# A change to a kernel

A Trainium2 kernel in raw Bass. Each change is traced through the code before it is run; then its result is given, and at the end why.

## The inputs

From the reference program:

~~~python
D_MODEL = 1024
BATCH = 1
SEQ = 1024
DEPTH = 1
SSM_WIDTH = D_MODEL // 2
SSM_GROUP = 16
SSM_GROUPS = SSM_WIDTH // SSM_GROUP
SSM_STATE = 64
N_HEADS = 8
HEAD_DIM = 64
ATTN_WIDTH = N_HEADS * HEAD_DIM
KV_DIM = HEAD_DIM
IDX_HEADS = 4
IDX_DIM = 64
INDEX_TOPK = 256
Q_BLOCK = 128
N_BRANCH = 2
D_FF = -(-8 * D_MODEL // (3 * 256)) * 256
RMS_EPS = 1e-6
DT_MIN = 1e-3
DT_MAX = 1e-1
IN_SIZES = (SSM_WIDTH, ATTN_WIDTH, KV_DIM, KV_DIM, IDX_HEADS * IDX_DIM, IDX_DIM, IDX_HEADS, N_BRANCH * D_MODEL)
IN_COLS = sum(IN_SIZES)
IN_SPLITS = tuple(int(s) for s in np.cumsum(IN_SIZES)[:-1])
DEPTH_2 = 2
SSD_HEAD_DIM = 64
SSD_WIDTH = D_MODEL
SSD_HEADS = SSD_WIDTH // SSD_HEAD_DIM
SSD_GROUPS = 4
SSD_STATE = 128
SSD_CONV = 4
SSD_CHUNK = 128
SSD_CONV_CH = SSD_WIDTH + 2 * SSD_GROUPS * SSD_STATE
DA_QK_DIM = 64
DA_V_DIM = 128
DA_HEADS = D_MODEL // DA_V_DIM
DA_QK_WIDTH = DA_HEADS * 2 * DA_QK_DIM
DA_WIDTH = DA_HEADS * DA_V_DIM
REL_BUCKETS = 32
REL_MAX_DIST = 128
def setup_inputs(seed=0):
    out = dict(first_inputs(seed))
    for name, value in second_inputs(seed + 1).items():
        if name != "x":
            out[name + "_2"] = value
    return out
def setup_inputs(seed=0):
    import zlib
    import numpy as np
    out = dict(_drawn_inputs(seed))
    spreads = {}
    factors = {'norm1_g': 3.127,
     'A_re': 8.0,
     'B_re': 3.105,
     'B_im': 3.172,
     'C_re': 3.15,
     'C_im': 3.205,
     'b_glu': 8.0,
     'q_norm_g': 8.0,
     'k_norm_g': 8.0,
     'idx_k_norm_g': 6.019}
    for name, (base, spread) in spreads.items():
        noise = np.random.default_rng([zlib.crc32(name.encode()), seed]).standard_normal(out[name].shape)
        drawn = base * np.exp(spread * noise) if base else spread * noise
        out[name] = __import__('jax').numpy.asarray(drawn.astype(out[name].dtype))
    for name, factor in factors.items():
        out[name] = (out[name] * factor).astype(out[name].dtype)
    return out
~~~

## The kernel

This version passes the check below. Parts that the changes do not touch are left out, as marked.

~~~python
from contextlib import ExitStack
import numpy as np
import concourse.bass as bass
from concourse import mybir
from concourse.alu_op_type import AluOpType as ALU
F32 = mybir.dt.float32
F32R = mybir.dt.float32r
U32 = mybir.dt.uint32
ACT = mybir.ActivationFunctionType
AX = mybir.AxisListType
P = 128
L = 1024
D = 1024
TT = L // P
KD = D // P
NC = 512
EPS = 1e-6
DMA = 16
# ... lines 19 to 47 left out
    def sem(self, name):
        sem = self.ctx.enter_context(self.nc.semaphore(f"{self.tag}_{name}"))
        self.numbers.append(sem.num)
        return sem
# ... lines 52 to 55 left out
        self.eng, self.sem, self.base, self.n = eng, sem, 0, 0
# ... lines 57 to 64 left out
    def turn(self, r, per):
        self.start, self.per = self.base + self.n, per
        self.base, self.n = self.start + r * per, 0
# ... lines 68 to 119 left out
    def load(self, eng, sem):
        at = 0
        for src in self.loads:
            n = src.shape[1]
            eng.dma_start(self.raw[:, :, at:at + n], src.rearrange("(k p) n -> p k n", p=P)).then_inc(sem, DMA)
            at += n
# ... lines 126 to 136 left out
        ld = [pl.sem(f"x_loaded{t}") for t in range(TT)]
        g_ld = pl.sem("gain_loaded")
# ... lines 139 to 142 left out
        mean = pl.sem("mean_ready")
        root = pl.sem("root_ready")
        inv = pl.sem("inverse_ready")
# ... lines 146 to 240 left out
        self.E = self.wide[:, 0:S_E].rearrange("p (a j c) -> p a j c", a=2, c=S_C)
# ... lines 242 to 251 left out
    def load(self, eng):
        n = 3 * S_J
        eng.dma_start(self.small[:, 0:3, :], self.src[:, 0:n].rearrange("p (a j) -> p a j", a=3)).then_inc(self.loaded, DMA)
        eng.dma_start(self.BC[:, :, :, :], self.src[:, n:].rearrange("p (a j c) -> p a j c", a=4, c=S_CH)).then_inc(self.loaded, DMA)
# ... lines 256 to 278 left out
    N = len(chunks) * G
    at, PW, cB, CP, Wn, E = ss.at, ss.PW, ss.cB, ss.CP, ss.Wn, ss.E
# ... lines 281 to 292 left out
        summed = pl.sem("group_summed")
        moved = pl.sem("group_moved")
# ... lines 295 to 306 left out
                def load(c):
                    seg, col, width = chunks[c]
                    if c >= 2:
                        sp.wait_ge(split, c - 1)
                    sp.dma_start(raw[:, :, :width], seg[0].rearrange("(k p) n -> p k n", p=P)[:, :, col:col + width]).then_inc(w_ld, DMA)
# ... lines 312 to 473 left out
def reduce_tokens(nc, tag, AT, W, res, out, g, turns=None, XT=None, pre=None):
    K = W.shape[0]
    KT = K // P
    N = 2 * KT
# ... lines 478 to 489 left out
        ld = [pl.sem(f"item_loaded{s}") for s in range(2)]
        res_ld = pl.store_sem("residual_loaded")
        g_ld = pl.sem("gain_loaded")
# ... lines 493 to 496 left out
        summed = pl.sem("tile_summed")
        added = pl.sem("tile_added")
        squared = pl.sem("squares_summed")
        mean = pl.sem("mean_ready")
        root = pl.sem("root_ready")
        inv = pl.sem("inverse_ready")
# ... lines 503 to 699 left out
def swiglu_up(nc, tag, XT, Wg, Wu, hT, pre):
    F = Wg.shape[1]
# ... lines 702 to 714 left out
        summed = pl.sem("group_summed")
# ... lines 716 to 779 left out
def merge_branches(nc, tag, ysT, yaT, Ws, Wa, gT, mT):
    KS = 4
    G = 2 * KD
# ... lines 783 to 787 left out
        part = pl.sb("part", [P, 2, 2, NC])
# ... lines 789 to 793 left out
        g_ld = [pl.sem(f"gates_loaded{s}") for s in range(2)]
        first = pl.sem("first_branch_summed")
        summed = pl.sem("group_summed")
# ... lines 797 to 860 left out
A_H, A_D = 8, 64
I_H = 4
# ... lines 863 to 868 left out
def sparse_prepare(nc, tag, p1, gains, F, V, wi, ident, ss, kept):
# ... lines 870 to 872 left out
    with Place(nc, tag) as pl:
# ... lines 874 to 881 left out
        ld = [pl.sem(f"rows_loaded{s}") for s in range(2)]
        g_ld = pl.sem("gains_loaded")
        ones = pl.sem("ones_ready")
        squared = pl.sem("squared")
        mean = pl.sem("mean_ready")
        root = pl.sem("root_ready")
        copied = pl.sem("raw_columns_copied")
        inv = pl.sem("inverse_ready")
# ... lines 890 to 894 left out
        moved = pl.sem("scan_group_moved")
        out_st = [pl.sem(f"scan_stored{b}") for b in range(B)]
        with nc.Block() as block:
# ... lines 898 to 928 left out
            def _(pool):
# ... lines 930 to 933 left out
                for t in range(TT):
# ... lines 935 to 938 left out
                    for q0, n, c in ((0, A_H, 0), (A_H, 1, K0 - Q0), (A_H + 1, 1, KI0 - Q0)):
                        v = row[:, s, c:c + n * A_D].rearrange("p (h d) -> p h d", d=A_D)
                        last = pool.tensor_tensor(sq[:, s, q0:q0 + n, :], v, v, ALU.mult)
                    last.then_inc(squared, 1)
            @block.scalar
            def _(act):
                def move(i):
                    b = i % B
                    act.wait_ge(made, i + 1)
                    if i >= B:
                        act.wait_ge(out_st[b], i // B * DMA)
                    if i % 2 == 0:
                        act.activation(stage[:, b, :], acc[:, b, :], ACT.Copy).then_inc(moved, 1)
                    else:
                        act.activation(stage[0:S_CH, b, :], acc[0:S_CH, b, :], ACT.Copy).then_inc(moved, 1)
                for t in range(TT):
# ... lines 955 to 961 left out
                    act.activation(wi[:, t:t + 1, :], row[:, s, WI0 - Q0:R].unsqueeze(1), ACT.Copy,
                                   scale=I_H ** -0.5 * A_D ** -0.5).then_inc(copied, 1)
# ... lines 964 to 971 left out
            def _(dve):
                link = Link(dve, chain)
                dve.wait_ge(g_ld, 12 * DMA)
                for t in range(TT):
# ... lines 976 to 985 left out
                    for q0, n, c, o in ((0, A_H, 0, 0), (A_H, 1, K0 - Q0, 4), (A_H, 1, K0 - Q0, 4.5),
                                        (A_H + 1, 1, KI0 - Q0, 7), (A_H + 1, 1, KI0 - Q0, 7.5)):
                        dst = xs[:, s, :, :].rearrange("p a b -> p (a b)")[:, int(o * P):int(o * P) + n * A_D]
                        last = dve.tensor_tensor(dst.rearrange("p (h d) -> p h d", d=A_D),
# ... lines 990 to 1029 left out
def masks_and_gates(nc, tag, F, wi, M, XT, Wg, gT, constants):
    FIRST = TOPK // P
    CW, G, B = 2 * P, 4, 4
# ... lines 1033 to 1044 left out
    with Place(nc, tag) as pl:
# ... lines 1046 to 1073 left out
        summed = pl.sem("group_summed")
        moved = pl.sem("group_moved")
# ... lines 1076 to 1078 left out
        def junk(b):
            at = {0: (0, 0), 1: (0, width[0]), 2: (0, width[0] + width[1]), 3: (3, 0), 4: (2, 0), 5: (1, 0)}[b]
            return rel[:, at[0], :].bitcast(mybir.dt.bfloat16)[:, at[1]:at[1] + width[b]]
        with nc.Block() as block:
            @block.sync
            def _(sp):
                def load(c):
                    sp.dma_start(w[:, c % 2, :, :], Wv[:, :, c * CW:(c + 1) * CW]).then_inc(w_ld[c % 2], DMA)
# ... lines 1087 to 1123 left out
            def _(act):
# ... lines 1125 to 1137 left out
                for i in range(ROUNDS):
                    act.wait_ge(probed, i + 1)
                    for b in ON_ACT:
                        act.activation(junk(b), scores(b), ACT.Sign, bias=probe.bitcast(F32)[:, b:b + 1],
                                       accum_out=found[:, b:b + 1]).then_inc(counted, 1)
# ... lines 1143 to 1149 left out
            def _(dve):
# ... lines 1151 to 1164 left out
                for i in range(ROUNDS):
# ... lines 1166 to 1171 left out
                    for b in ON_DVE:
                        link.mark(dve.tensor_scalar(junk(b), scores(b), probe.bitcast(F32)[:, b:b + 1], 0.0, ALU.is_ge, ALU.add,
                                                    accum_out=found[:, b:b + 1]))
# ... lines 1175 to 1185 left out
                def count_above(some):
                    for b in some:
                        link.mark(dve.tensor_scalar(junk(b), scores(b), limit[:, b:b + 1], 0.0, ALU.is_gt, ALU.add,
                                                    accum_out=above[:, b:b + 1]))
# ... lines 1190 to 1235 left out
def attend_and_scan(nc, tag, F, V, M, ident, yT, p1, prm, kept, ysT):
    PAIRS = A_H // 2
    N = 2 * TT
# ... lines 1239 to 1249 left out
    with Place(nc, tag) as pl:
        raw = pl.sb("raw", [P, 2, L])
        X = pl.sb("X", [P, 2, 2, L], F32R)
        K = pl.sb("K", [P, 2, L], F32R)
        S = pl.sb("S", [P, 3, L])
        E = pl.sb("E", [P, 2, L])
        ET = pl.sb("ET", [P, 2, TT, 2, P])
        least = pl.sb("least", [P, 4, 1])
        part = pl.sb("part", [A_D, 2, P])
        yo = pl.sb("yo", [P, L])
        s_wide = pl.sb("s_wide", [P, S_E])
        pS = pl.ps("pS", [P, 2, 2, NC])
        pE = pl.ps("pE", [P, TT, P])
        pO = pl.ps("pO", [P, 2, P])
# ... lines 1264 to 1277 left out
        CP = s_wide[:, :].rearrange("p (j a n) -> p a j n", a=2, n=P)
        t1, t2 = (F[:, r, :].rearrange("p (j c) -> p j c", c=S_C) for r in (5, 6))
        skip_w, m8, bias = F[:, 7, 0:S_W], F[:, 7, S_W:S_W + S_J], F[:, 7, S_W + S_J:S_W + S_J + 4]
# ... lines 1281 to 1287 left out
        expd = pl.sem("exp_done")
        turned = pl.sem("exp_transposed")
        moved = pl.sem("exp_moved")
        summed = pl.sem("values_summed")
        inv = pl.sem("inverse_ready")
# ... lines 1293 to 1313 left out
        gate = pl.sem("mix_gates_ready")
        gated = pl.sem("mix_gated")
        s_st = pl.sem("scan_output_stored")
        with nc.Block() as block:
# ... lines 1318 to 1377 left out
            def _(pe):
                def logits(n):
                    h, qb, a = n // N, n % N // 2, n % 2
                    if n % N == 0:
                        pe.wait_ge(x_split, h + 1)
                    if n >= 2:
                        pe.wait_ge(masked, n - 1)
                    for c in range(0, (qb + 1) * P, NC):
                        k = min(NC, (qb + 1) * P - c)
                        for part in range(2):
                            mm = pe.matmul(pS[:, a, c // NC, 0:k], X[:, h % 2, a, qb * P:(qb + 1) * P], K[:, part, c:c + k],
                                           start=part == 0, stop=part == 1)
                    mm.then_inc(dots, 1)
                def turn(n):
                    qb, a = n % N // 2, n % 2
                    pe.wait_ge(expd, n + 1)
                    if n:
                        pe.wait_ge(moved, n)
                    for c in range(qb + 1):
                        mm = pe.transpose(pE[:, c, :], E[:, a, c * P:(c + 1) * P], ident[:, :])
                    mm.then_inc(turned, 1)
                def values(q):
                    qb = q % TT
                    pe.wait_ge(moved, 2 * q + 2)
                    if q:
                        pe.wait_ge(o_mv, 2 * q)
                    for c in range(qb + 1):
                        mm = pe.matmul(pO[:, :, :].rearrange("p a n -> p (a n)"), V[:, c, :],
                                       ET[:, q % 2, c, :, :].rearrange("p a n -> p (a n)"), start=c == 0, stop=c == qb)
                    mm.then_inc(summed, 1)
# ... lines 1408 to 1606 left out
            def _(act):
# ... lines 1608 to 1612 left out
                def exps(n):
                    qb, a = n % N // 2, n % 2
                    wide = (qb + 1) * P
                    act.wait_ge(masked, n + 1)
                    if n >= 2:
                        act.wait_ge(turned, n - 1)
                    act.activation(E[:, a, 0:wide], S[:, n % 3, 0:wide], ACT.Exp, scale=-1.0, bias=least[:, n % 4, :]).then_inc(expd, 1)
                def move(n):
                    q, qb, a = n // 2, n % N // 2, n % 2
                    act.wait_ge(turned, n + 1)
                    if q >= 2:
                        act.wait_ge(summed, q - 1)
                    act.activation(ET[:, q % 2, 0:qb + 1, a, :], pE[:, 0:qb + 1, :], ACT.Copy).then_inc(moved, 1)
# ... lines 1626 to 1672 left out
D_H, D_QK, D_V = 8, 64, 128
# ... lines 1674 to 1676 left out
SKEW = 3 * P
def even_inputs(nc, tag, XT, pre, rest, Wx, cw, cb, ident, bcT, xbt, rel_bias, one_hot, skew, far, lam, lam_src):
    G, B = 8, 4
    chunks = [(Wx, None, True, ACT.Copy, i * NC, NC) for i in range(Wx.shape[1] // NC)]
    conv_groups = len(chunks) * G
    for W, dst, features, func in rest:
# ... lines 1683 to 1685 left out
    N = len(chunks) * G
    with Place(nc, tag) as pl:
# ... lines 1688 to 1709 left out
        summed = pl.sem("group_summed")
        moved = pl.sem("group_moved")
# ... lines 1712 to 1718 left out
        kept = pl.sem("tokens_moved")
# ... lines 1720 to 1727 left out
        expd = pl.sem("exps_ready")
# ... lines 1729 to 1739 left out
        with nc.Block() as block:
# ... lines 1741 to 1758 left out
            def _(pe):
                def turn(m):
                    pe.wait_ge(gated, m + 1)
                    if m == 1:
                        pe.wait_ge(row_mv, D_H)
                    if m >= 2:
                        pe.wait_ge(kept, m - 1)
                    for k in range(TT):
                        mm = pe.transpose(pT[:, m % 2, k, :], y[:, m % 2, k * P:(k + 1) * P], ident[:, :])
                    mm.then_inc(turned, 1)
# ... lines 1769 to 1774 left out
                for i in range(N):
                    c, g, s = i // G, i % G, i // G % 2
                    W, dst, features, func, col, width = chunks[c]
# ... lines 1778 to 1795 left out
            def _(act):
                def gate(m):
                    act.wait_ge(conved, m + 1)
                    act.activation(y[:, m % 2, :], y[:, m % 2, :], ACT.Silu).then_inc(gated, 1)
                def keep(m):
                    act.wait_ge(turned, m + 1)
                    if m >= 2:
                        act.wait_ge(t_st[m % 2], m // 2 * DMA)
                    act.activation(t[:, m % 2, :, :], pT[:, m % 2, :, :], ACT.Copy).then_inc(kept, 1)
# ... lines 1805 to 1812 left out
                for i in range(N):
                    W, dst, features, func, col, width = chunks[i // G]
# ... lines 1815 to 1841 left out
            def _(dve):
# ... lines 1843 to 1876 left out
                dve.tensor_reduce(ls[:, 0:2], lp[:, :, :], AX.X, ALU.add).then_inc(dot, 1)
                dve.wait_ge(padded, 1)
                dve.wait_ge(expd, 1)
# ... lines 1880 to 1899 left out
            def _(pool):
# ... lines 1901 to 1903 left out
                def store_tokens(m):
                    pool.wait_ge(kept, m + 1)
# ... lines 1906 to 1911 left out
                for i in range(N):
                    c, g = i // G, i % G
                    W, dst, features, func, col, width = chunks[c]
# ... lines 1915 to 1934 left out
                for b in range(B):
                    pool.wait_ge(out_st[b], (D_H + len(whole)) // B * DMA)
# ... lines 1937 to 1940 left out
def ssd_mixer(nc, tag, dt, xbt, bcT, z, prm, ident, yT):
# ... lines 1942 to 1944 left out
    with Place(nc, tag) as pl:
# ... lines 1946 to 1963 left out
        with nc.Block() as block:
# ... lines 1965 to 2000 left out
            def _(act):
                act.wait_ge(loaded, 5 * DMA)
                act.activation(hd[:, 2, :], hd[:, 1, :], ACT.Exp).then_inc(post, 1)
                act.wait_ge(pre, 1)
                act.activation(v2[1], v2[1], ACT.Exp, scale=-1.0).then_inc(post, 1)
                act.wait_ge(post, 2)
                act.activation(v2[0], v2[1], ACT.Ln, bias=1.0).then_inc(post, 1)
# ... lines 2008 to 2010 left out
                act.activation(p2[EA], ps0[:, 0, :], ACT.Exp)
                act.activation(p2[EL], ps0[:, 1, :], ACT.Exp)
                act.wait_ge(pre, 2)
                act.activation(p2[DS], v2[2], ACT.Exp).then_inc(s_act, 1)
# ... lines 2015 to 2021 left out
        X = pl.sb("X", [P, 2, X2 + G2 * N2])
# ... lines 2023 to 2041 left out
        ld = [pl.sem(f"chunk_loaded{s}") for s in range(2)]
# ... lines 2043 to 2066 left out
        passed_sp = pl.sem("passed_sync")
# ... lines 2068 to 2073 left out
        with nc.Block() as block:
            @block.sync
            def _(sp):
                sp.sem_inc(yt_free, 1)
                def load(c, s):
                    sp.dma_start(X[:, s, :], xbt[bass.ds(c * P, P), 0:XB2]).then_inc(ld[s], DMA)
                    sp.dma_start(BC[:, s, :, :], bcT[:, bass.ds(c * P, P)].rearrange("(g n) l -> n g l", n=P)
                                 ).then_inc(ld[s], DMA)
                    sp.dma_start(Z[:, s, :], z[bass.ds(c * P, P), :]).then_inc(ld[s], DMA)
                def store(c):
                    sp.wait_ge(ev, 2 * c + 3)
                    sp.sem_inc(passed_sp, 1)
                    sp.dma_start(yT[:, bass.ds(c * P, P)].rearrange("(k p) l -> p k l", p=P), YT[:, :, :]
                                 ).then_inc(out_st, DMA)
                    sp.wait_ge(out_st, (c + 1) * DMA)
                    sp.sem_inc(yt_free, 1)
                load(0, 0)
                load(1, 1)
                def body(c, s, r):
                    sp.wait_ge(tr, 2 * c + 6)
                    sp.sem_inc(passed_sp, 1)
                    load(c + 2, s)
                    store(c)
                pairs(sp, NCH - 2, body)
# ... lines 2098 to 2100 left out
            def _(pool):
                def body(c, s, r):
                    pool.wait_ge(tr, 2 * c + 2)
                    pool.tensor_copy(cp[:, s, :, :].unsqueeze(2), pr[:, :, bass.ds(c, 1), :]).then_inc(cop, 1)
                    pool.wait_ge(cop, c + 1)
                    if s == 1:
                        pool.wait_ge(rS, 4 * c)
                    else:
                        pool.wait_ge(yt, c + 1)
                    pool.tensor_tensor(TA[:, :, :], tri[:, :].unsqueeze(1).to_broadcast([P, H2, P]),
                                       cp[:, s, A0, :].unsqueeze(2).to_broadcast([P, H2, P]), ALU.mult).then_inc(ta, 1)
                    pool.wait_ge(ld[s], (r + 1) * 3 * DMA)
                    pool.wait_ge(yd, c + 1)
                    pool.tensor_tensor(heads(Xd[:, :]), heads(X[:, s, 0:X2]), bc64(cp[:, s, DT, :]), ALU.mult).then_inc(xd, 1)
                    pool.wait_ge(xd, c + 1)
                    pool.wait_ge(ns, c + 1)
                    pool.tensor_tensor(heads(Xs[:, :]), heads(Xd[:, :]), bc64(cp[:, s, DS, :]), ALU.mult).then_inc(xs, 1)
                    pool.tensor_tensor(heads(XD[:, :]), heads(X[:, s, 0:X2]), bc64(hd[:, 3, :]), ALU.mult).then_inc(xs, 1)
                    pool.wait_ge(xs, 2 * c + 2)
                    pool.wait_ge(yt, c + 2)
                    pool.tensor_tensor(Y[:, :], Y[:, :], XD[:, :], ALU.add).then_inc(y1, 1)
                pairs(pool, NCH, body)
            @block.tensor
            def _(pe):
                pe.sem_inc(yd, 1)
                pe.sem_inc(ns, 1)
                pe.sem_inc(tr, 4)
                def body(c, s, r):
                    pe.wait_ge(ld[s], (r + 1) * 3 * DMA)
# ... lines 2130 to 2154 left out
                    for g in range(G2):
                        mm = pe.matmul(pYo[:, g * 256:(g + 1) * 256], X[:, s, X2 + g * P:X2 + (g + 1) * P],
# ... lines 2157 to 2159 left out
                    for h in range(2):
                        for k in range(4):
                            kk = 4 * h + k
                            mm = pe.transpose(pR[:, h, k, :], Y[:, kk * P:(kk + 1) * P], ident[:, :])
                        mm.then_inc(tr, 1)
                pairs(pe, NCH, body)
            @block.scalar
            def _(act):
                act.sem_inc(lt, 2)
                def body(c, s, r):
                    for i in range(G2):
                        act.wait_ge(msk, 4 * c + i + 3)
                        act.wait_ge(sc, 4 * c + i + 1)
                        for h in range(4):
                            e = act.activation(LT[:, i % 2, h, :], R[:, i % 2, h, :], ACT.Exp,
                                               bias=cp[:, s, NA, 4 * i + h:4 * i + h + 1])
                        e.then_inc(lt, 1)
                    act.wait_ge(y2, c + 1)
                    act.activation(SQ[:, :], Y[:, :], ACT.Square, accum_out=sm[:, 0:1]).then_inc(sq, 1)
                    act.wait_ge(mn, c + 1)
                    act.activation(sm[:, 2:3], sm[:, 1:2], ACT.Sqrt).then_inc(rt, 1)
                pairs(act, NCH, body)
            @block.vector
            def _(dve):
                dve.sem_inc(msk, 2)
                dve.sem_inc(sc, 2)
                dve.sem_inc(ev, 1)
                dve.sem_inc(yt, 1)
                link = Link(dve, chain2)
                link(dve.memset(ST[:, :], 0.0))
                dve.sem_inc(stt, 1)
                def body(c, s, r):
                    if s == 0:
                        link.turn(r, 4)
# ... lines 2194 to 2219 left out
                    dve.wait_ge(rt, c + 1)
                    dve.reciprocal(sm[:, 3:4], sm[:, 2:3]).then_inc(iv, 1)
                    dve.wait_ge(iv, c + 1)
                    dve.tensor_scalar(Y[:, :], Y[:, :], sm[:, 3:4], None, ALU.mult).then_inc(yn, 1)
                    dve.wait_ge(yt_free, c + 1)
                    for h in range(2):
                        dve.wait_ge(tr, 2 * c + h + 5)
                        dve.tensor_tensor(YT[:, 4 * h:4 * h + 4, :], pR[:, h, :, :],
                                          nw[:, 4 * h:4 * h + 4].unsqueeze(2).to_broadcast([P, 4, P]),
                                          ALU.mult).then_inc(ev, 1)
                    if s == 1:
                        link.end(NCH // 2)
                pairs(dve, NCH, body)
def bucket_one_hot():
    rel = 2 * P - 1 - np.arange(SKEW)
    n = np.maximum(rel, 0)
    exact = BUCKETS // 2
    large = exact + (np.log(np.maximum(n, 1).astype(np.float32) / exact) / np.log(MAX_DIST / exact)
                     * (BUCKETS - exact)).astype(np.int32)
# ... lines 2239 to 2244 stand in the diff
        near = pl.sb("near", [P, D_H, NEAR])
        X = pl.sb("X", [P, 2, 6, L], F32R)
        VG = pl.sb("VG", [P, 2, 2, TT, D_V])
        B = pl.sb("B", [P, 2, L])
        S = pl.sb("S", [P, 2, 2, L])
        E = pl.sb("E", [P, 2, 2, L])
        W = pl.sb("W", [P, 2, L])
        ET = pl.sb("ET", [P, 2, TT, P])
        mx = pl.sb("mx", [P, 4, 2, 4])
        O = pl.sb("O", [P, 2, TT, D_V])
        junk = pl.sb("junk", [P, 2, D_V])
        hs = pl.sb("hs", [P, 2, 4, TT])
        YT = pl.sb("YT", [P, TT, P])
        sw = pl.sb("sw", [P, 1])
        pS = pl.ps("pS", [P, 2, 2, NC])
        pE = pl.ps("pE", [P, TT, P])
# ... lines 2261 to 2272 stand in the diff
        expd = pl.sem("exp_done")
        inv = pl.sem("weights_ready")
        comb = pl.sem("halves_combined")
        turned = pl.sem("turned")
        moved = pl.sem("moved")
        summed = pl.sem("values_summed")
        kept = pl.sem("output_kept")
        sqd = pl.sem("output_squared")
        hm = pl.sem("head_mean")
        hr = pl.sem("head_root")
        hi = pl.sem("head_inverse")
        hn = pl.sem("head_normed")
        gat = pl.sem("head_gated")
        h_tr = pl.sem("head_transposed")
        h_mv = pl.sem("head_moved")
        yt_free = pl.sem("YT_free")
        out_st = pl.store_sem("out_stored")
        def heads(eng, body):
            for h in range(D_H):
                body(h, h % 2, h // 2, h == 0, h == D_H - 1)
        with nc.Block() as block:
            @block.sync
            def _(sp):
                sp.dma_start(sw[:, :], subln.rearrange("(p o) -> p o", o=1), allow_slow_non_contiguous=True).then_inc(w_ld, DMA)
                n = D_H * SKEW - 1
# ... lines 2298 to 2311 stand in the diff
                def load(h, s):
                    if h >= 2:
                        pool.wait_ge(logits_done, h - 1)
                    for q in range(2):
                        rows = slice(q * D_QK, (q + 1) * D_QK)
                        pool.dma_start(X[rows, s, 0:2, :], qkT[q][h * P:(h + 1) * P, :].rearrange("(a p) t -> p a t", a=2)).then_inc(x_ld[s], DMA)
                        for i in range(2):
                            pool.dma_start(X[rows, s, 2 + 2 * i:4 + 2 * i, :],
                                           qkT[i][D + h * P:D + (h + 1) * P, :].rearrange("(a p) t -> p a t", a=2)).then_inc(x_ld[s], DMA)
                def store(h):
                    pool.wait_ge(h_mv, 2 * h + 3)
                    pool.dma_start(yT[bass.ds(h * P, P), :], YT[:, :, :].rearrange("p a b -> p (a b)")).then_inc(out_st, DMA)
                    pool.wait_ge(out_st, (h + 1) * DMA)
                    pool.sem_inc(yt_free, 1)
                load(0, 0)
                load(1, 1)
                for h in range(D_H):
                    if h + 2 < D_H:
                        load(h + 2, h % 2)
                    store(h)
            @block.tensor
            def _(pe):
# ... lines 2334 to 2378 stand in the diff
                def body(h, s, r, first, last):
                    if first:
                        logits(h, s, 0)
                        logits(h, s, 1)
                    for k in range(TT):
                        if k + 2 < TT:
                            logits(h, s, k + 2)
                        elif not last:
                            logits(h + 1, 1 - s, k + 2 - TT)
                        if k > 0:
# ... lines 2389 to 2396 stand in the diff
                turn_head(D_H - 1, 1, 0)
                turn_head(D_H - 1, 1, 1)
            @block.vector
            def _(dve):
                dve.sem_inc(masked, 2)
                dve.sem_inc(comb, 2)
                dve.sem_inc(h_mv, 1)
                dve.sem_inc(gat, 2)
# ... lines 2405 to 2438 stand in the diff
                    dve.wait_ge(kept, (h + 1) * TT + 2)
                    dve.tensor_tensor(O[:, s, :, :], O[:, s, :, :], hs[:, s, 3, :].unsqueeze(2).to_broadcast([P, TT, D_V]),
                                      ALU.mult).then_inc(hn, 1)
                def move_head(h, i):
                    dve.wait_ge(h_tr, 2 * h + i + 5)
                    if i == 0:
                        dve.wait_ge(yt_free, h + 1)
                    at = i * (TT // 2)
                    dve.tensor_scalar(YT[:, at:at + TT // 2, :], pE[:, TT // 2:TT, :], sw[:, :], 1.0 - LAM_INIT,
                                      ALU.mult, ALU.mult).then_inc(h_mv, 1)
                def body(h, s, r, first, last):
                    if first:
                        bias(h, s, 0)
                    for k in range(TT):
                        if k + 1 < TT:
# ... lines 2454 to 2466 stand in the diff
                move_head(D_H - 1, 1)
            @block.scalar
            def _(act):
                act.sem_inc(expd, 4)
# ... lines 2471 to 2505 stand in the diff
                def body(h, s, r, first, last):
                    if first:
                        act.wait_ge(near_ld, D_H * DMA)
                        set_bias(h, s)
                        exps(h, 0)
                    for k in range(TT):
                        if k + 1 < TT:
                            exps(h, k + 1)
                        elif not last:
                            exps(h + 1, 0)
                        move(h, k)
                        if k > 0:
                            keep(h, s, k - 1)
                            squares(h, s, k - 1)
                        elif not first:
                            keep(h - 1, 1 - s, TT - 1)
                            squares(h - 1, 1 - s, TT - 1)
                        if k == 1 and not first:
                            root(h - 1, 1 - s)
                        if k == 3 and not last:
                            set_bias(h + 1, 1 - s)
                heads(act, body)
                keep(D_H - 1, 1, TT - 1)
                squares(D_H - 1, 1, TT - 1)
                root(D_H - 1, 1)
R_H, R_D = 16, 128
# ... lines 2532 to 2546 left out
def odd_recurrence(nc, tag, XT, W, lower, masks, norm_w, ident, yT, pre):
    C = TT
# ... lines 2549 to 2551 left out
    Wv = W.rearrange("(k p) n -> p k n", p=P)
# ... lines 2553 to 2569 left out
    for n in range(-1, R_H + 2):
        A, B, Cs, Pn = kind(n)
        for half in range(2):
            if Cs:
                turns["O", n - 2, half] = len(turns)
# ... lines 2575 to 2577 left out
    with Place(nc, tag) as pl:
# ... lines 2579 to 2585 left out
        F = pl.sb("F", [P, 3, L])
        V = pl.sb("V", [P, 2, C, R_D])
        G = pl.sb("G", [P, 2, C, R_D])
# ... lines 2589 to 2592 left out
        KT = pl.sb("KT", [P, 2, C, R_D])
# ... lines 2594 to 2596 left out
        O = pl.sb("O", [P, 2, C, R_D])
        junk = pl.sb("junk", [P, 2, R_D])
        hs = pl.sb("hs", [P, 2, 4, C])
# ... lines 2600 to 2603 left out
        pO = pl.ps("pO", [P, 2, NC])
        pS = pO[:, :, 2 * R_D:3 * R_D]
# ... lines 2606 to 2613 left out
        summed = pl.sem("group_summed")
        moved = pl.sem("group_moved")
# ... lines 2616 to 2620 left out
        ds = pl.sem("exponents_ready")
# ... lines 2622 to 2633 left out
        sqd = pl.sem("output_squared")
# ... lines 2635 to 2657 left out
        with nc.Block() as block:
            @block.sync
            def _(sp):
                def load(o):
                    what, h = head_of(o)
                    if o >= 2:
                        sp.wait_ge(split, o - 1)
                    for i in range(2):
                        col = (2 * what + i) * R_W + h * R_D
                        sp.dma_start(raw[:, :, i * P:(i + 1) * P], Wv[:, :, col:col + P]).then_inc(w_ld, DMA)
# ... lines 2668 to 2673 left out
                load(1)
                def step(n, j):
                    A, B, Cs, Pn = kind(n)
                    g = fill_of(n, j)
                    if g is not None and g % 4 == 3 and g // 4 + 2 < CHUNKS:
                        load(g // 4 + 2)
                    if Cs and j == 6:
                        sp.wait_ge(tm, turns["O", n - 2, 1] + 1)
# ... lines 2682 to 2684 left out
                        sp.sem_inc(yt_free, 1)
                items(step)
            @block.tensor
            def _(pe):
                def group(g):
# ... lines 2690 to 2693 left out
                    if g >= 2:
                        pe.wait_ge(moved, g - 1)
# ... lines 2696 to 2704 left out
                    mm.then_inc(summed, 1)
                def turn(key, of):
                    k = turns[key]
                    if k:
                        pe.wait_ge(tm, k)
                    for c in range(4):
                        mm = pe.transpose(pK[:, c, :], of(4 * key[2] + c), ident[:, :])
                    mm.then_inc(tr, 1)
                def step(n, j):
# ... lines 2714 to 2738 left out
                    if B:
                        i = m * C + j
                        if j == 0:
                            pe.wait_ge(moved, 4 * ig_chunk(m) + 4)
# ... lines 2743 to 2745 left out
                        if i >= 2:
                            pe.wait_ge(sqd, i - 1)
                        pe.matmul(pS[:, j % 2, 0:R_D], KT[:, sb, j, :], V[:, sb, j, :], start=True, stop=True,
                                  skip_group_check=True)
                        pe.matmul(pO[:, j % 2, 0:R_D], AT[:, sb, j, :], V[:, sb, j, :], start=True, stop=False)
                        pe.wait_ge(su, i + 1)
                        pe.matmul(pO[:, j % 2, 0:R_D], F[:, m % 3, j * P:(j + 1) * P], ST[:, :], start=False,
# ... lines 2753 to 2761 left out
            def _(dve):
# ... lines 2763 to 2793 left out
                def step(n, j):
                    A, B, Cs, Pn = kind(n)
                    m, s, sb = n - 1, n % 2, 1 - n % 2
                    if Cs and j == 0:
                        dve.wait_ge(sqd, (n - 1) * C)
                        dve.tensor_scalar(hs[:, s, 1, :], hs[:, s, 0, :], 1.0 / R_D, EPS, ALU.mult, ALU.add).then_inc(hm, 1)
                        dve.wait_ge(hr, n - 1)
                        dve.reciprocal(hs[:, s, 3, :], hs[:, s, 2, :]).then_inc(hi, 1)
# ... lines 2802 to 2819 left out
                    if A and j < LEVELS:
                        h = HALVES[j]
                        dve.wait_ge(es, n * LEVELS + j + 1)
                        for e in range(2):
                            for w, x, u in ((1, Q, 1 - e), (0, KK, e)):
                                d = factors(n, j, w)[:, :, :, u, :]
                                last = dve.tensor_tensor(d, sides(x[:, s, :], h)[:, :, e, :, u, :], d, ALU.mult)
# ... lines 2827 to 2831 left out
                    if B:
# ... lines 2833 to 2842 left out
                        if j == 0 and m >= 2:
                            dve.wait_ge(tr, turns["O", m - 2, 1] + 1)
                        dve.tensor_copy(O[:, sb, j, :], pO[:, j % 2, 0:R_D]).then_inc(om, 1)
# ... lines 2846 to 2851 left out
            def _(act):
                def begin():
                    act.wait_ge(l_in, 1)
                    act.activation(lw[:, 0:2, :], lw[:, 0:2, :], ACT.Exp).then_inc(l_ex, 1)
                def evict(g):
                    o, q = g // 4, g % 4
                    what, h = head_of(o)
                    act.wait_ge(summed, g + 1)
# ... lines 2860 to 2875 left out
                def move(key, dst):
                    k = turns[key]
                    act.wait_ge(tr, k + 1)
                    if key[0] == "O":
                        act.activation(dst[:, 0::2, :], pK[:, 0::2, :], ACT.Copy, scale=nw[:, :])
                        act.activation(dst[:, 1::2, ::-1], pK[:, 1::2, :], ACT.Copy, scale=nw[:, :]).then_inc(tm, 1)
                    else:
                        act.activation(dst, pK[:, :, :], ACT.Copy).then_inc(tm, 1)
                def step(n, j):
# ... lines 2885 to 2929 left out
                    if B:
# ... lines 2931 to 2934 left out
                        act.activation(junk[:, j % 2, :], pO[:, j % 2, 0:R_D], ACT.Square,
                                       accum_out=hs[:, sb, 0, j:j + 1]).then_inc(sqd, 1)
                items(step, begin)
            @block.gpsimd
            def _(pool):
# ... lines 2940 to 2951 left out
                def exponents(n, j):
# ... lines 2953 to 2956 left out
                    for e in range(2):
# ... lines 2958 to 2960 left out
                        last = pool.tensor_tensor(factors(n, j, 0)[:, :, :, e, :], mid, b[:, :, :, e, :], ALU.subtract)
                    last.then_inc(ds, 1)
                def step(n, j):
# ... lines 2964 to 2967 left out
                    if A and j == 0:
                        if n:
                            pool.wait_ge(tr, turns["K", n - 1, 1] + 1)
                        for e in range(2):
                            b, edge = parity(BB[:, s, :], e), (P - 1) * (1 - e)
                            last = pool.tensor_tensor(parity(KE[:, :], e), b[:, :, edge:edge + 1].to_broadcast([P, C // 2, P]), b,
# ... lines 2974 to 2991 left out
V_AT = QK_AT + 2 * D
GATE_AT = V_AT + D
def build_program(nc, a, out):
# ... lines 2995 to 2997 left out
    kept = {"E": scratch("scan_decays", P, S_E), "m8": scratch("scan_radius", P, S_J), "CP": scratch("scan_out", P, S_CP),
# ... lines 2999 to 3005 left out
    vg, skew = scratch("v_g", L, 2 * D), scratch("skew", P * D_H * SKEW)
    yT, x3 = scratch("y_even", 2 * D, L), scratch("x3", L, D)
    yhT = scratch("y_odd", R_W, L)
    with ExitStack() as ctx:
        ident = ctx.enter_context(nc.sbuf_tensor("ident", [P, P], F32))
# ... lines 3011 to 3013 left out
        with ExitStack() as first:
# ... lines 3015 to 3023 left out
            with Place(nc, "att") as pa:
                F = pa.sb("F", [P, 8, L])
# ... lines 3026 to 3088 left out
~~~

## The check

Each version is built for the chip and then run in the instruction-level simulator with its race detector on. The run must end, and the outputs must be finite and agree with the reference within bounds. A version can fail by a data race, a semaphore race, a deadlock, NaN or inf, wrong values, a read of memory that it has not written, or a refusal by the build. The simulator fills memory that was never written with NaN and refuses most reads of bytes that still belong to an earlier tile. The race detector takes semaphore waits and drains, with what follows from them, as order. Queue order serves between TensorE's matmuls and transposes, except in the row-tile case below; on another engine it does not order a compute instruction's write after an earlier compute instruction's read, whatever the distance. It also counts as data races, when nothing orders them, two engines on one PSUM bank and 32-partition quadrant, reads included; two matmuls from different row tiles of one tiling mode into one bank and quadrant; and two Pool instructions in which different Q7 cores both read or both write the same 16 partitions, the cores being counted from each operand's start partition. A wait on an engine's compute instruction covers its earlier compute instructions. Most reads of SBUF or PSUM bytes last written under another tensor's name are refused, padding included.

## Change 1, to the kernel above

~~~diff
--- before.py
+++ after.py
@@ -2239,6 +2239,7 @@
     bucket = np.where(n < exact, n, np.minimum(large, BUCKETS - 1))
     bucket = np.where(rel < 0, BUCKETS, bucket)
     return (bucket[None, :] == np.arange(BUCKETS + 1)[:, None]).astype(np.float32)
+ORDER, GATE_STEP, TURN_STEPS = (0, 7, 1, 6, 2, 5, 3, 4), 3, (4, 6)
 def diff_attend(nc, tag, qkT, vg, skew, far, lam, subln, ident, yT):
     N = 2 * TT
     with Place(nc, tag) as pl:
@@ -2261,12 +2262,12 @@
         pO = pl.ps("pO", [P, 2, NC])
         near_ld = pl.sem("near_loaded")
         x_ld = [pl.store_sem(f"parts_loaded{s}") for s in range(2)]
-        vg_ld = [pl.sem(f"values_loaded{s}") for s in range(2)]
+        v_ld = [pl.sem(f"values_loaded{s}") for s in range(2)]
+        g_ld = [pl.sem(f"gates_loaded{s}") for s in range(2)]
         w_ld = pl.sem("weight_loaded")
         b_in = pl.sem("bias_ready")
         logits_done = pl.sem("head_logits_ready")
         passed = pl.sem("passed")
-        passed_sp = pl.sem("passed_sync")
         passed_pool = pl.sem("passed_pool")
         dots = pl.sem("logits_ready")
         masked = pl.sem("logits_biased")
@@ -2298,14 +2299,17 @@
                 ahead = skew[P - 1:P - 1 + P * n].rearrange("(p n) -> p n", n=n)
                 for h in range(D_H):
                     sp.dma_start(near[:, h, :], ahead[:, h * SKEW:h * SKEW + NEAR]).then_inc(near_ld, DMA)
-                def body(h, s, r):
+                def load(ld, i, h):
+                    sp.dma_start(VG[:, h % 2, i, :, :], vg[:, bass.ds(i * D + h * P, P)].rearrange("(t p) d -> p t d", p=P)
+                                 ).then_inc(ld[h % 2], DMA)
+                for h in range(2):
+                    load(v_ld, 0, h)
+                    load(g_ld, 1, h)
+                for h in range(2, D_H):
+                    sp.wait_ge(summed, (h - 1) * TT + 2)
+                    load(v_ld, 0, h)
                     sp.wait_ge(gat, h + 1)
-                    sp.sem_inc(passed_sp, 1)
-                    for i in range(2):
-                        sp.dma_start(VG[:, s, i, :, :], vg[:, bass.ds(i * D + h * P, P)].rearrange("(t p) d -> p t d", p=P)
-                                     ).then_inc(vg_ld[s], DMA)
-                for h in range(D_H):
-                    body(h, h % 2, h // 2)
+                    load(g_ld, 1, h)
             @block.gpsimd
             def _(pool):
                 pool.sem_inc(yt_free, 1)
@@ -2334,45 +2338,47 @@
                 pe.sem_inc(turned, 2)
                 pe.sem_inc(summed, 2)
                 pe.sem_inc(h_tr, 4)
-                def logits(h, s, qb):
-                    if qb == 0:
+                def logits(h, s, k):
+                    qb = ORDER[k]
+                    if k == 0:
                         pe.wait_ge(x_ld[s], (h // 2 + 1) * 6 * DMA)
                     for a in range(2):
-                        n = h * N + 2 * qb + a
+                        n = h * N + 2 * k + a
                         pe.wait_ge(masked, n + 1)
                         for c in range(0, (qb + 1) * P, NC):
-                            k = min(NC, (qb + 1) * P - c)
+                            n_cols = min(NC, (qb + 1) * P - c)
                             for part in range(2):
-                                mm = pe.matmul(pS[:, a, c // NC, 0:k], X[:, s, a, qb * P:(qb + 1) * P],
-                                               X[:, s, 2 + 2 * part + a, c:c + k], start=part == 0, stop=part == 1)
+                                mm = pe.matmul(pS[:, a, c // NC, 0:n_cols], X[:, s, a, qb * P:(qb + 1) * P],
+                                               X[:, s, 2 + 2 * part + a, c:c + n_cols], start=part == 0, stop=part == 1)
                         mm.then_inc(dots, 1)
-                    if qb == TT - 1:
+                    if k == TT - 1:
                         pe.wait_ge(dots, (h + 1) * N)
                         pe.sem_inc(logits_done, 1)
-                def values(h, s, r, qb):
-                    m = h * TT + qb
-                    if qb == 0:
-                        pe.wait_ge(vg_ld[s], (r + 1) * 2 * DMA)
+                def values(h, s, r, k):
+                    qb = ORDER[k]
+                    m = h * TT + k
+                    if k == 0:
+                        pe.wait_ge(v_ld[s], (r + 1) * DMA)
                     pe.wait_ge(moved, m + 2)
                     pe.wait_ge(kept, m + 1)
                     for c in range(qb + 1):
-                        mm = pe.matmul(pO[:, qb % 2, 0:D_V], ET[:, qb % 2, c, :], VG[:, s, 0, c, :],
+                        mm = pe.matmul(pO[:, k % 2, 0:D_V], ET[:, k % 2, c, :], VG[:, s, 0, c, :],
                                        start=c == 0, stop=c == qb)
                     mm.then_inc(summed, 1)
-                def turn(h, qb):
-                    m = h * TT + qb
+                def turn(h, k):
+                    qb = ORDER[k]
+                    m = h * TT + k
                     pe.wait_ge(comb, m + 3)
                     pe.wait_ge(moved, m + 1)
-                    if qb == TT // 2:
-                        pe.wait_ge(h_mv, 2 * h + 1)
+                    if k - 1 in TURN_STEPS:
+                        pe.wait_ge(h_mv, max(1, 2 * h + TURN_STEPS.index(k - 1)))
                     for c in range(qb + 1):
-                        mm = pe.transpose(pE[:, c, :], W[:, qb % 2, c * P:(c + 1) * P], ident[:, :])
+                        mm = pe.transpose(pE[:, c, :], W[:, k % 2, c * P:(c + 1) * P], ident[:, :])
                     mm.then_inc(turned, 1)
                 def turn_head(h, s, i):
                     pe.wait_ge(gat, h + 3)
                     pe.wait_ge(h_mv, 2 * h + i + 1)
-                    if i == 0:
-                        pe.wait_ge(moved, (h + 1) * TT + 1)
+                    pe.wait_ge(moved, (h + 1) * TT + 1 + (TURN_STEPS[i] if h < D_H - 1 else 0))
                     for c in range(TT // 2):
                         mm = pe.transpose(pE[:, TT // 2 + c, :], O[:, s, i * (TT // 2) + c, :], ident[:, :])
                     mm.then_inc(h_tr, 1)
@@ -2389,8 +2395,8 @@
                             values(h, s, r, k - 1)
                         elif not first:
                             values(h - 1, 1 - s, r if s else r - 1, TT - 1)
-                        if k in (2, 3) and not first:
-                            turn_head(h - 1, 1 - s, k - 2)
+                        if k in TURN_STEPS and not first:
+                            turn_head(h - 1, 1 - s, TURN_STEPS.index(k))
                         turn(h, k)
                 heads(pe, body)
                 values(D_H - 1, 1, (D_H - 1) // 2, TT - 1)
@@ -2405,34 +2411,37 @@
                 dve.wait_ge(w_ld, DMA)
                 def gate(h, s):
                     dve.wait_ge(hn, h + 1)
-                    dve.wait_ge(vg_ld[s], (h // 2 + 1) * 2 * DMA)
+                    dve.wait_ge(g_ld[s], (h // 2 + 1) * DMA)
                     dve.tensor_tensor(O[:, s, :, :], O[:, s, :, :], VG[:, s, 1, :, :], ALU.mult).then_inc(gat, 1)
-                def bias(h, s, qb):
-                    w, m = (qb + 1) * P, h * TT + qb
-                    v = mx[:, qb % 4, :, :]
-                    if qb == 0:
+                def bias(h, s, k):
+                    qb = ORDER[k]
+                    w, m = (qb + 1) * P, h * TT + k
+                    v = mx[:, k % 4, :, :]
+                    if k == 0:
                         dve.wait_ge(b_in, 2 * (h + 1))
                     for a in range(2):
                         dve.wait_ge(dots, 2 * m + a + 1)
                         dve.wait_ge(expd, 2 * m + a + 1)
                         dve.sem_inc(passed, 1)
-                        dve.tensor_tensor_reduce(S[:, qb % 2, a, 0:w], pS[:, a, :, :].rearrange("p a b -> p (a b)")[:, 0:w],
+                        dve.tensor_tensor_reduce(S[:, k % 2, a, 0:w], pS[:, a, :, :].rearrange("p a b -> p (a b)")[:, 0:w],
                                                  B[:, s, L - w:L], -D_QK ** -0.5, -GONE, ALU.add, ALU.min,
                                                  v[:, a, 0:1]).then_inc(masked, 1)
-                def combine(h, qb):
-                    m, w = h * TT + qb, (qb + 1) * P
-                    v = mx[:, qb % 4, :, :]
+                def combine(h, k):
+                    qb = ORDER[k]
+                    m, w = h * TT + k, (qb + 1) * P
+                    v = mx[:, k % 4, :, :]
                     dve.wait_ge(expd, 2 * m + 6)
                     dve.reciprocal(v[:, :, 3:4], v[:, :, 2:3]).then_inc(inv, 1)
                     dve.wait_ge(inv, 2 * m + 1)
                     dve.tensor_scalar(v[:, 1, 3:4], v[:, 1, 3:4], lam[:, :], v[:, 0, 2:3], ALU.mult, ALU.mult).then_inc(inv, 1)
                     dve.wait_ge(inv, 2 * m + 2)
                     dve.wait_ge(turned, m + 1)
-                    dve.scalar_tensor_tensor(W[:, qb % 2, 0:w], E[:, qb % 2, 1, 0:w], v[:, 1, 3:4], E[:, qb % 2, 0, 0:w],
+                    dve.scalar_tensor_tensor(W[:, k % 2, 0:w], E[:, k % 2, 1, 0:w], v[:, 1, 3:4], E[:, k % 2, 0, 0:w],
                                              ALU.mult, ALU.add).then_inc(comb, 1)
-                def norm(h, s):
+                def mean(h, s):
                     dve.wait_ge(sqd, (h + 1) * TT + 2)
                     dve.tensor_scalar(hs[:, s, 1, :], hs[:, s, 0, :], 1.0 / D_V, EPS, ALU.mult, ALU.add).then_inc(hm, 1)
+                def norm(h, s):
                     dve.wait_ge(hr, h + 1)
                     dve.reciprocal(hs[:, s, 3, :], hs[:, s, 2, :]).then_inc(hi, 1)
                     dve.wait_ge(hi, h + 1)
@@ -2454,13 +2463,17 @@
                             bias(h, s, k + 1)
                         elif not last:
                             bias(h + 1, 1 - s, 0)
+                        if k == GATE_STEP and not first:
+                            gate(h - 1, 1 - s)
+                        if k in TURN_STEPS and not first:
+                            move_head(h - 1, TURN_STEPS.index(k))
                         combine(h, k)
                         if k == 1 and not first:
+                            mean(h - 1, 1 - s)
+                        if k == 2 and not first:
                             norm(h - 1, 1 - s)
-                            gate(h - 1, 1 - s)
-                        if k in (2, 3) and not first:
-                            move_head(h - 1, k - 2)
                 heads(dve, body)
+                mean(D_H - 1, 1)
                 norm(D_H - 1, 1)
                 gate(D_H - 1, 1)
                 move_head(D_H - 1, 0)
@@ -2471,35 +2484,39 @@
                 act.sem_inc(moved, 1)
                 act.sem_inc(sqd, 2)
                 act.sem_inc(kept, 2)
-                def keep(h, s, qb):
-                    act.wait_ge(summed, h * TT + qb + 3)
-                    act.wait_ge(inv, 2 * (h * TT + qb) + 2)
-                    if qb == 0:
+                def keep(h, s, k):
+                    qb = ORDER[k]
+                    act.wait_ge(summed, h * TT + k + 3)
+                    act.wait_ge(inv, 2 * (h * TT + k) + 2)
+                    if k == 0:
                         act.wait_ge(h_tr, 2 * h + 2)
-                    act.activation(O[:, s, qb, :], pO[:, qb % 2, 0:D_V], ACT.Copy, scale=mx[:, qb % 4, 0, 3:4]).then_inc(kept, 1)
+                    act.activation(O[:, s, qb, :], pO[:, k % 2, 0:D_V], ACT.Copy, scale=mx[:, k % 4, 0, 3:4]).then_inc(kept, 1)
                 def set_bias(h, s):
                     if h >= 2:
                         act.wait_ge(masked, 2 + (h - 1) * N)
                     act.activation(B[:, s, 0:L - NEAR].unsqueeze(1),
                                    far[:, h:h + 1].unsqueeze(2).to_broadcast([P, 1, L - NEAR]), ACT.Copy).then_inc(b_in, 1)
                     act.activation(B[:, s, L - NEAR:L].unsqueeze(1), near[:, h:h + 1, :], ACT.Copy).then_inc(b_in, 1)
-                def exps(h, qb):
-                    m, w = h * TT + qb, (qb + 1) * P
+                def exps(h, k):
+                    qb = ORDER[k]
+                    m, w = h * TT + k, (qb + 1) * P
                     act.wait_ge(comb, m + 1)
                     for a in range(2):
                         act.wait_ge(masked, 2 * m + a + 3)
-                        act.activation(E[:, qb % 2, a, 0:w], S[:, qb % 2, a, 0:w], ACT.Exp, scale=-1.0, bias=mx[:, qb % 4, a, 0:1],
-                                       accum_out=mx[:, qb % 4, a, 2:3]).then_inc(expd, 1)
-                def move(h, qb):
-                    m = h * TT + qb
+                        act.activation(E[:, k % 2, a, 0:w], S[:, k % 2, a, 0:w], ACT.Exp, scale=-1.0, bias=mx[:, k % 4, a, 0:1],
+                                       accum_out=mx[:, k % 4, a, 2:3]).then_inc(expd, 1)
+                def move(h, k):
+                    qb = ORDER[k]
+                    m = h * TT + k
                     act.wait_ge(turned, m + 3)
                     act.wait_ge(summed, m + 1)
-                    act.activation(ET[:, qb % 2, 0:qb + 1, :], pE[:, 0:qb + 1, :], ACT.Copy).then_inc(moved, 1)
-                def squares(h, s, qb):
-                    m = h * TT + qb
+                    act.activation(ET[:, k % 2, 0:qb + 1, :], pE[:, 0:qb + 1, :], ACT.Copy).then_inc(moved, 1)
+                def squares(h, s, k):
+                    qb = ORDER[k]
+                    m = h * TT + k
                     act.wait_ge(kept, m + 3)
                     act.wait_ge(sqd, m + 1)
-                    act.activation(junk[:, qb % 2, :], O[:, s, qb, :], ACT.Square, accum_out=hs[:, s, 0, qb:qb + 1]).then_inc(sqd, 1)
+                    act.activation(junk[:, k % 2, :], O[:, s, qb, :], ACT.Square, accum_out=hs[:, s, 0, qb:qb + 1]).then_inc(sqd, 1)
                 def root(h, s):
                     act.wait_ge(hm, h + 1)
                     act.activation(hs[:, s, 2, :], hs[:, s, 1, :], ACT.Sqrt).then_inc(hr, 1)
~~~

### Trace

1. The hunks in order.
- Module constants `ORDER`, `GATE_STEP`, `TURN_STEPS`.
- Semaphores: `vg_ld` splits into `v_ld` and `g_ld`; `passed_sp` goes.
- SP: V and gate halves of `VG` load separately, V on `summed`, gate on `gat`.
- PE: `logits`, `values`, `turn` run by step k with block `qb = ORDER[k]`; the `h_mv` and `moved` waits in `turn` and `turn_head` change; `turn_head` moves to steps 4 and 6.
- DVE: `bias`, `combine` by k; `norm` splits into `mean` (k=1) and `norm` (k=2); `gate` at k=3; `move_head` at 4 and 6, before `combine`.
- ACT: `keep`, `exps`, `move`, `squares` by k; slots by k, output rows by qb.

2. PSUM layout. `pS` takes 8 KiB, `pE` 4 KiB, `pO` 4 KiB: all 16 KiB. `pE[:, 0:4]` is one bank, `pE[:, 4:8]` the next; call them low and high. `ORDER` gives qb 0,1,2,3 at k=0,2,4,6 (low only) and 7,6,5,4 at k=1,3,5,7 (both). `turn_head` writes high, `move_head` reads high.

3. Can `turn_head(h-1, ., 0)` at step 4 write high while ACT still reads it? `moved` starts at 1, so move(h,k) brings it to 8h+k+2. The wait `(h + 1) * TT + 1 + TURN_STEPS[i]`, called with h-1, is 8h+5: move(h,3), the last reader of high before step 4. At step 6 it is 8h+7: move(h,5). After the loop, h=7 adds 0 and asks for 65, which is move(7,7) = 56+7+2. ACT's high reads are closed.

4. Can `turn` overwrite high before DVE has read it? `h_mv` starts at 1 and move_head(h',i) brings it to 2h'+i+2. At k=5, `k - 1` is 4 and the wait is max(1, 2h) = move_head(h-1,0). At k=7 it is 2h+1 = move_head(h-1,1). Head 0 asks for 1 both times, met by the initial increment. Turns at k=1 and 3 of head h follow turn(h-1,7) on PE, whose wait was for move_head(h-2,1). Between steps 4 and 5, turn(h,4) writes only c 0..2, and move(h,4) reads only those: low, while DVE reads high. The Trainium skill's PSUM page makes one bank × quadrant the unit of a collision, and low and high are different banks, so these differ. `turn_head` itself waits `2 * h + i + 1`, the previous `move_head`. No conflict.

5. Slots by k. Eight steps a head make k%2 = m%2 and k%4 = m%4.
- `pS`: logits waits masked ≥ 2m+a+1; bias(m,a) gives 2m+a+3, so bias(m-1,a) has read.
- `S`: bias waits expd ≥ 2m+a+1; exps(m,a) gives 2m+a+5, so exps(m-2,a) has read.
- `E`: exps waits comb ≥ m+1, combine(m-2).
- `W`: combine waits turned ≥ m+1, turn(m-2).
- `ET`: move waits summed ≥ m+1, values(m-2); values waits moved ≥ m+2, move(m).
- `pO`: values waits kept ≥ m+1, keep(m-2).
- `mx` column 3: keep(m) precedes exps(m+4) on ACT, and combine(m+4) waits for that.
Widths differ between neighbours, so could stale columns be read? Every producer and consumer uses the same qb: w in bias, exps, combine; c in 0..qb in turn, move, values. Nothing unwritten is read.

6. Shadowing: the old inner `k` in `logits` is now `n_cols`, so `k == TT - 1` tests the step. logits(h,7) issues at body step 5, before logits(h+1,0) at step 6, so `dots` reaches (h+1)·16 there.

7. SP loads. Does V for head h land on data still in use? For h=2 the wait is summed ≥ 10; values(0,7) gives 7+3 = 10. For h=7 it is 50 = values(5,7) = 47+3. Gate: gat starts at 2, gate(h) gives h+3, and `gat >= h + 1` is gate(h-2). The halves are separate bytes (`i`). PE waits v_ld[s] ≥ (r+1)·16 and DVE g_ld[s] likewise, one DMA per head each. Could two DMAs on one of these semaphores be in flight together? The second is issued only after PE or DVE passed the wait for the first, through `summed` or `gat`. No mixed count. `passed_sp` has no waiter among the printed lines of this function, where its only use is the removed block.

8. Tail of a head. mean(h-1) at DVE k=1 waits sqd ≥ 8h+2 = squares(h-1,7), ACT step 0. root(h-1) at ACT step 1 waits hm ≥ h. norm(h-1) at DVE k=2 waits hr ≥ h, then `hi`, then kept ≥ 8h+2, all of head h-1's keeps. Its in-place write of `O` also needs the squares to have read `O`: the sqd wait in `mean` blocks the same DVE stream earlier, so that covers it. gate waits hn ≥ h. keep(h+1,0) overwrites `O` only after h_tr ≥ 2h+4 = turn_head(h-1,1). squares(h+1) writes `hs` after root(h-1) on ACT, which waited for the mean that read it. By qb, all eight rows of `O` and eight columns of `hs` are filled.

9. Deadlock, steps 1 to 2: does `mean` wait on something behind `root`? squares(h-1,7) sits at ACT step 0. Before it come exps(h,1), move(h,0) and keep(h-1,7), which need bias(h,1), combine(h,0), turn(h,0), values(h-1,7); DVE has finished its part of these before `mean`. ACT step 1 ahead of `root` needs bias(h,2), combine(h,1) and values(h,0); both DVE items precede `mean`. No cycle.

10. Deadlock, steps 3 to 7. DVE step 4 is bias(h,5), move_head(h-1,0), combine(h,4). PE step 4 is logits(h,6), values(h,3), turn_head, turn(h,4). logits(h,6) needs bias(h,5), ahead of `move_head`; values(h,3) needs move(h,3) and hence combine(h,3), DVE step 3; turn_head needs gate, also step 3. bias(h,5) needs logits(h,5), PE step 3. Step 6 is alike: logits(h+1,0) needs bias(h,7), which needs logits(h,7) of PE step 5. turn(h,5) waits for move_head at DVE step 4, before anything needing turn(h,5).

11. Pool: move_head(h-1,0) waits yt_free ≥ h, the count after store(h-2), which needs h_mv ≥ 2h-1 = move_head(h-2,1) in body h-1. load(h+2) follows store(h-1), met at body h step 6, and is needed at body h+1 step 6. After the loop, turn_head(7,0) needs gat ≥ 10 from gate(7); turn_head(7,1) needs h_mv ≥ 16, move_head(7,0). DVE issues them in that order and ends.

12. Values: each block keeps its own sum order, bias slice `L-w:L` and weights; only the sequence of blocks changes. Operands keep their engines and memories, and no tile grows. Lines between that could rebind `ORDER` are left out, so that point rests unseen.

13. Weighing: no fault is found. The riskiest new access is `turn_head` writing the high bank of `pE` amid head h's turns; the `moved` wait 8h+5 or 8h+7 closes it before, and the `h_mv` wait at k=5 and 7 after. The forecast is a pass.

Verdict before the run: it passes the check (chance of passing: 93 in 100).

### Result

The version passed the check. It also gave the right result on a Trainium2 chip.

## Why change 1 passed

A near version deadlocked:

~~~text
DeadlockException: Deadlock detected!
simulate(): machine quiescent with 5 timeline(s) still parked — deadlock:
  Core 0: DVE waits for PE, PE waits for DVE.
  The program has branches, so an instruction said to be still to come may never run.
  Core 0: DVE is stuck at I-19425 (EventSemaphore, just before kernel.py:2456): da_head_transposed (Sem226) is 4 and must be >= 5. PE I-17996 (Matmult, kernel.py:2383) would add 1, but comes 4 instructions after I-17992, where PE is stuck; 15 more instructions would add to it.
[cut]
~~~

From that version to this one (the hunks that bear on the fault; 3 others are left out):

~~~diff
--- before.py
+++ after.py
@@ -2240,5 +2240,5 @@
     bucket = np.where(rel < 0, BUCKETS, bucket)
     return (bucket[None, :] == np.arange(BUCKETS + 1)[:, None]).astype(np.float32)
-ORDER, GATE_AT, TURN_AT = (0, 7, 1, 6, 2, 5, 3, 4), 3, (4, 6)
+ORDER, GATE_STEP, TURN_STEPS = (0, 7, 1, 6, 2, 5, 3, 4), 3, (4, 6)
 def diff_attend(nc, tag, qkT, vg, skew, far, lam, subln, ident, yT):
     N = 2 * TT
@@ -2464,8 +2464,8 @@
                         elif not last:
                             bias(h + 1, 1 - s, 0)
-                        if k == GATE_AT and not first:
+                        if k == GATE_STEP and not first:
                             gate(h - 1, 1 - s)
-                        if k in TURN_AT and not first:
-                            move_head(h - 1, TURN_AT.index(k))
+                        if k in TURN_STEPS and not first:
+                            move_head(h - 1, TURN_STEPS.index(k))
                         combine(h, k)
                         if k == 1 and not first:
~~~

The easiest break is a name. `GATE_STEP` is read when the program is built, not when the function that uses it is defined, and the same module later executes `GATE_AT = V_AT + D`.

The near version called its step constant `GATE_AT`. The later assignment replaced 3 with `QK_AT + 3 * D`, at least 3072 for any offset `QK_AT` that is not negative (its own line is not printed), so `k == GATE_AT` never held and no `gate(h - 1, 1 - s)` was issued inside the loop. `gat` then stays at its initial 2, while `pe.wait_ge(gat, h + 3)` in `turn_head(0, ...)` needs 3. DVE reaches `move_head(0, 0)`, which waits `h_tr` ≥ 5 with 4 present.

The message agrees: DVE waits for PE at 4 of 5, and PE, stuck just before that head's transposes, waits for DVE. Of the three waits in `turn_head`, `moved` is raised by ACT, and `h_mv` ≥ 1 is met from the start, so `gat` is the one left; the message does not name it.

The `max(1, ...)` in `turn` matters only at head 0, k = 5, where it asks for 1 in place of 0, which the initial increment already meets. The deciding rule, the late lookup of a global, is Python's and not the chip's. With the rename, `gate` runs at k = 3, before `move_head` at 4.

The trace in hindsight. The forecast was right. Step 10 decided it: `gate` at DVE step 3 lies ahead of the `move_head` that needs PE's `turn_head`. Step 12 rested on lines left out and doubted only `ORDER`; a printed line, `GATE_AT = V_AT + D`, shows that a similar module name is taken, and the trace did not compare the other two new constants with it. The pass settles that none of the three constants is rebound harmfully, and the simulator pass and the chip's right result settle steps 3, 4 and 9 to 11 for this program.

To carry over. When a change adds module-level constants read inside kernel builder functions, check every later module assignment for the same name, because the value used is the one at build time; a step that silently never matches removes the increments that other engines wait for.
